# A change to a kernel

A Trainium2 kernel in Tile for eight cores. Each change is traced through the code before it is run; then its result is given, and at the end why.

## The inputs

From the reference program:

~~~python
D_MODEL = 2048
BATCH = 1
SEQ = 128
DEPTH = 2
DEC_BATCH = 1
DEC_SEQ = 512
PAST_LEN = 128
GRID_W = 64
N_DIR = 2
EPS = 1e-6
ROPE_BASE = 10000.0
GLA_HEADS = 6
GLA_DK = 64
GLA_DV = 128
GLA_WIDTH = GLA_HEADS * GLA_DV
GLA_QK_WIDTH = GLA_HEADS * GLA_DK
GLA_LORA = 16
GLA_CHUNK = 64
GLA_GATE_NORM = 16.0
GLA_LOG_DECAY_MIN = -1.0
CM_GROUPS = 4
CM_GROUP_DIM = 128
CM_WIDTH = CM_GROUPS * CM_GROUP_DIM
CM_CHUNK = 128
RW_HEADS = 12
RW_HEAD_DIM = 64
RW_WIDTH = RW_HEADS * RW_HEAD_DIM
RW_DECAY_LORA = 64
RW_ICLR_LORA = 64
RW_GN_EPS = 64e-5
MIX_WIDTH = GLA_WIDTH + CM_WIDTH + RW_WIDTH
SPLIT_SIZES = (GLA_QK_WIDTH, GLA_QK_WIDTH, GLA_WIDTH, GLA_WIDTH, GLA_LORA,
               CM_WIDTH, CM_WIDTH, CM_WIDTH,
               RW_WIDTH, RW_WIDTH, RW_WIDTH, RW_WIDTH, RW_DECAY_LORA, RW_ICLR_LORA)
IN_WIDTH = 7056
kernel_name = 'hybrid_gla_chunkmlp_rwkv7_dit_step'
_first_inputs = setup_float32
_narrow_inputs = setup_float32
~~~

The reference program's inputs, by name, type and shape, before any split over the cores:

~~~text
x_prompt: bfloat16 [1, 128, 2048]
x_sample: bfloat16 [1, 512, 2048]
state_gla: bfloat16 [1, 2, 2, 6, 64, 128]
state_rwkv: bfloat16 [1, 2, 2, 12, 64, 64]
c: bfloat16 [1, 2048]
c_ctx: bfloat16 [2048]
w_mod: bfloat16 [2, 2048, 6144]
b_mod: bfloat16 [2, 6144]
norm_w: bfloat16 [2, 2048]
w_in: bfloat16 [2, 2048, 7056]
w_out: bfloat16 [2, 2048, 2048]
gla_a2: bfloat16 [2, 2, 16, 384]
gla_a_bias: bfloat16 [2, 2, 384]
gla_norm_w: bfloat16 [2, 768]
cm_norm_w: bfloat16 [2, 512]
cm_ws: bfloat16 [2, 4, 128, 128]
cm_bs: bfloat16 [2, 4, 128]
rw_w0: bfloat16 [2, 2, 768]
rw_w2: bfloat16 [2, 2, 64, 768]
rw_a0: bfloat16 [2, 2, 768]
rw_a2: bfloat16 [2, 2, 64, 768]
rw_kk: bfloat16 [2, 768]
rw_ka: bfloat16 [2, 768]
rw_rk: bfloat16 [2, 12, 64]
rw_gn_w: bfloat16 [2, 768]
final_norm_w: bfloat16 [2048]
~~~

## The kernel

This version passes the check below. Parts that the changes do not touch are left out, as marked.

~~~python
import numpy as np
import ml_dtypes
from contextlib import ExitStack
from concourse import mybir
import concourse.bass as bass
ACT = mybir.ActivationFunctionType
ALU = mybir.AluOpType
BF = mybir.dt.bfloat16
F32 = mybir.dt.float32
I32 = mybir.dt.int32
NCORE = 8
T = 640
NT = 5
NCH = 10
C0 = float(np.exp(-0.5))
SEGS = ((0, 0, 128), (1, 128, 640))
HSEGS = (((0, 0, 128), (1, 128, 384)), ((1, 384, 640),))
HALF = ((0, 384), (384, 640))
TILES = (1, 2, 0, 3)
FW = (6, 7, 2, 3, 4, 5, 8, 9)
def input_shard_spec():
    return {}
def _consts():
# ... lines 24 to 50 left out
    mm = m % 64
# ... lines 52 to 60 left out
    row, col = t // 64, t % 64
# ... lines 62 to 78 left out
    return arr.astype(ml_dtypes.bfloat16), off
def kernel(tc, ins, outs):
    with ExitStack() as es:
        _build(es, tc, ins, outs)
def _build(es, tc, ins, outs):
    nc = tc.nc
    es.enter_context(nc.allow_low_precision(reason="bf16 data"))
    GR = [list(range(NCORE))]
# ... lines 87 to 90 left out
    big = es.enter_context(tc.sbuf_pool(name="bigs", bufs=1))
# ... lines 92 to 95 left out
    tp = es.enter_context(tc.sbuf_pool(name="tp", bufs=2))
# ... lines 97 to 100 left out
    def tab(vals):
        e = vals[0]
        slope = vals[1] - vals[0]
        if slope:
            e = e + slope * pid
        for j in range(1, 8):
            d = vals[j] - vals[j - 1] - slope
            if d:
                e = e + d * ((pid + (8 - j)) >> 3)
        return nc.s_assert_within(e, min(vals), max(vals), skip_runtime_bounds_check_because="a table over the 8 core indices") if not isinstance(e, int) else e
    def PB(w="R", dt=F32):
        return pb.tile([128, 1024 if dt == F32 else 2048], dt, name="pb" + w)
    def PS(dt=F32):
        return psm.tile([128, 512 if dt == F32 else 1024], dt, name="pst")
    def V(t, lo, n):
        return t[:, lo:lo + n]
    mm = nc.tensor.matmul
    arr, off = _consts()
    cdram = nc.inline_tensor(arr)
    CW = arr.shape[1]
    C = cst.tile([128, CW], BF, name="C")
    CE = off["cent"][0]
    nc.sync.dma_start(out=C[:, 0:CE], in_=cdram[:, 0:CE])
    def cc_(k, lo=0, n=None):
        o, w = off[k]
        return C[:, o + lo:o + (w if n is None else lo + n)]
    ident = cc_("ident")
# ... lines 128 to 135 left out
    MK = cst.tile([128, 4], F32, name="MK")
    R = list(range(8))
# ... lines 138 to 142 left out
    prm = cst.tile([128, 128], BF, name="prm")
    nc.vector.memset(prm[:], 0.0)
    ROW = {}
    rr = [0]
    def addrow(name, n, at=None):
        if at is not None:
            rr[0] = at
        ROW[name] = rr[0]
        rr[0] += n
        return ROW[name]
    def load_wmod(l, parts, r_=None):
        v = ins["w_mod"][l].rearrange("(kt p) n -> p kt n", p=128)
        r_ = {} if r_ is None else r_
        for s in parts:
            t = wm_p.tile([128, 16, 256], BF, name="wmod")
            nc.sync.dma_start(out=t[:], in_=v[:, :, bass.ds(256 * pid + 2048 * s, 256)])
            r_[s] = t
        return r_
    def two(v):
        return v.rearrange("r (a n) -> r a n", n=64)
    def pair_rows(v, r0, n):
        w = v.rearrange("r (g n) -> r g n", n=64)
        nc.sync.dma_start(out=prm[r0:r0 + n, :].rearrange("r (a n) -> r a n", a=2), in_=w[:, bass.ds(pid, 2, step=4), :])
    xin = st.tile([128, 2, T], BF, name="rh")[:].rearrange("p a b -> p (a b)").rearrange("p (t n) -> p t n", t=NT)
# ... lines 167 to 201 left out
    PR = cst.tile([128, 128], F32, name="PR")
    def after(ins, anchor):
        if anchor:
            tc.add_manual_dep(ins.ins, anchor[-1].ins.name,
                              mybir.DependencyInfo(mybir.DependencyClass.NoSync, mybir.DependencyReason.DATA),
                              reason="spread over the solve")
    def prm_t(lo, hi_, anchor=()):
        pp_ = PS(BF)
        after(nc.tensor.transpose(pp_[:, 0:hi_ - lo], prm[lo:hi_, :], ident[lo:hi_, lo:hi_]), anchor)
        nc.vector.tensor_copy(PR[:, lo:hi_], pp_[:, 0:hi_ - lo])
    prm_t(0, 32)
    def col(name, i=0):
        r = ROW[name] + i
        return PR[:, r:r + 1]
    t4 = [0, 0, 0, 0, 1, 1, 1, 1]
    oG = [0 if c < 6 else c - 5 for c in R]
    def offs(a, second):
        return tab([a + 64 * c for c in R]), tab(second)
    WSPEC = {
# ... lines 221 to 235 left out
    WORD = ["WA", "LO", "K", "R", "V", "QK", "GV", "RG", "GG"]
    def load_win(l, names, d=None, gate=None):
        v = ins["w_in"][l].rearrange("(kt p) n -> p kt n", p=128)
        d = {} if d is None else d
        for nm in names:
            t = wp.tile([128, 16, 16 if nm == "LO" else 128], BF, name="w" + nm)
# ... lines 242 to 250 left out
    def load_wout(l, gate=None):
        t = wp.tile([128, 8, 2, 256], BF, name="wout")
        v = ins["w_out"][l]
        if gate is not None:
            gate(t)
        cs = bass.ds(256 * pid, 256)
        nc.sync.dma_start(out=t[:, 0:6, 1, :], in_=v[0:768, cs].rearrange("(s p) n -> p s n", p=128))
        nc.sync.dma_start(out=t[:, 6:8, 1, :], in_=v[768:1024, cs].rearrange("(s p) n -> p s n", p=128))
        nc.sync.dma_start(out=t[0:64, :, 0, :], in_=v[1280:1792, cs].rearrange("(s p) n -> p s n", p=64))
        nc.sync.dma_start(out=t[64:128, 0:4, 0, :], in_=v[1024:1280, cs].rearrange("(s p) n -> p s n", p=64))
        nc.sync.dma_start(out=t[64:128, 4:8, 0, :], in_=v[1792:2048, cs].rearrange("(s p) n -> p s n", p=64))
        return t
    def load_small(l, eng):
        return load_small2(l, eng, load_small1(l, eng))
    def load_small1(l, eng):
        d = {}
        W2 = wp2.tile([128, 2, 128], BF, name="W2")
        A2 = wp2.tile([128, 2, 128], BF, name="A2")
# ... lines 269 to 276 left out
        GA2 = wp2.tile([128, 2, 64], BF, name="GA2")
# ... lines 278 to 282 left out
    def load_small2(l, eng, d):
        BSG = wp2.tile([128, 128], BF, name="BSG")
# ... lines 285 to 287 left out
        BSR = wp2.tile([128, 128], BF, name="BSR")
        eng.dma_start(out=BSR[:], in_=ins["cm_bs"][l, gR, :].to_broadcast([128, 128]))
        WS = t1p.tile([128, 2, 128], BF, name="WS")
        eng.dma_start(out=WS[:, 0, :], in_=ins["cm_ws"][l, gG, :, :].rearrange("a i j -> (a i) j"))
        eng.dma_start(out=WS[:, 1, :], in_=ins["cm_ws"][l, gR, :, :].rearrange("a i j -> (a i) j"))
        SI = t1p.tile([128, 2, 128], BF, name="SI")
# ... lines 294 to 297 left out
        SGI = wp2.tile([128, 128], BF, name="SGI")
# ... lines 299 to 303 left out
    def derive(l, d, anchor=()):
        derive1(l, d, anchor)
        derive2(l, d, anchor)
    def derive1(l, d, anchor=()):
        PC = wp2.tile([128, 16], F32, name="PC")
# ... lines 309 to 317 left out
        RKB = wp2.tile([128, 128], BF, name="RKB")
# ... lines 319 to 321 left out
    def derive2(l, d, anchor=()):
        WS, SI, BSG, BSR = d["WS"], d["SI"], d["BSG"], d["BSR"]
        p = PS(BF)
        WST = wp2.tile([128, 2, 128], BF, name="WST")
# ... lines 326 to 331 left out
        SIT = wp2.tile([128, 2, 128], BF, name="SIT")
# ... lines 333 to 336 left out
    xT = cst.tile([128, 2, T], F32, name="xT")
# ... lines 338 to 343 left out
    sc_t = cst.tile([128, 32], F32, name="sc_t")
    nc.scalar.activation(sc_t[:], PR[:, cr:cr + 32], ACT.Tanh, scale=0.5)
    nc.vector.tensor_scalar(sc_t[:], sc_t[:], 0.5, 0.5, ALU.mult, ALU.add)
    SC = cst.tile([128, 2, 16], BF, name="SC")
    nc.vector.tensor_tensor(SC[:].rearrange("p a k -> p (a k)"), sc_t[:], PR[:, cr:cr + 32], ALU.mult)
    MOD = [cst.tile([128, 6, 2], F32, name=f"mod{l}") for l in range(2)]
    def modulation(l, wmod, parts, alloc=lambda: PB("G")):
        M = MOD[l]
# ... lines 352 to 365 left out
    def rsqrt_small(ps, n, scale, eps, op=ALU.add):
        xs = tp.tile([128, 10], F32, name="rs_x")
        it = tp.tile([128, 10], I32, name="rs_i")
        y = tp.tile([128, 10], F32, name="rs_y")
        tt = tp.tile([128, 10], F32, name="rs_t")
# ... lines 371 to 379 left out
    def rsqrt_act(ps, n, scale, eps_ap):
        xs = tp.tile([128, 10], F32, name="rq_x")
        y = tp.tile([128, 10], F32, name="rq_y")
        nc.scalar.activation(xs[:, 0:n], ps, ACT.Sqrt, scale=scale, bias=eps_ap)
        nc.vector.reciprocal(y[:, 0:n], xs[:, 0:n])
        return y
    def stats(pieces, nh, rhs_n, which=None):
        p = PB(which) if which else PS()
        for t in range(NT):
            for i, (sq, rhs) in enumerate(pieces):
                mm(p[:, t * nh:(t + 1) * nh], lhsT=sq[:, t * 128:(t + 1) * 128], rhs=rhs,
                   start=i == 0, stop=i == len(pieces) - 1)
        return p[:, 0:NT * nh]
    def bcast(y, nh, which="R"):
        w = 128 // nh
        yb_ = tp.tile([128, 10], BF, name="ybf")
        nc.vector.tensor_copy(yb_[:, 0:NT * nh], y[:, 0:NT * nh])
        p = PB(which)
        for t in range(NT):
            for h in range(nh):
                mm(p[h * w:(h + 1) * w, t * 128:(t + 1) * 128], lhsT=yb_[:, t * nh + h:t * nh + h + 1].to_broadcast([128, w]),
                   rhs=ident, start=True, stop=True)
        return p[:, 0:T]
    def gather(dst, src, pat, tag):
        with tc.collective(replica_groups=GR, shared_outs=[dst], sems=1) as cc:
            (recv,) = cc.sems
            inc = cc.remote_dma_broadcast_einops(dst, src, remote_sem=recv, repeat=pat)
            cc.wait_inc(recv, inc, acquire=[dst])
    def rms(tag):
        sq = [sb("xsq0"), sb("xsq1")]
        for a, b in HALF:
            for j in range(2):
                nc.scalar.activation(sq[j][:, a:b], xT[:, j, a:b], ACT.Square)
        p = stats([(sq[0], cc_("ones", 0, 1)), (sq[1], cc_("ones", 0, 1))], 1, 1)
        mine = tp.tile([128, NT], F32, name="ssm")
        every = tp.tile([128, 8, NT], F32, name="sse")
        nc.vector.tensor_copy(mine[:], p)
        gather(every[:], mine[:], "R p j -> S p R j", tag)
        if tag == "r0":
            dum = tp.tile([128, 1], F32, name="dum")
            nc.scalar.activation(dum[:], sq[1][:, T - 1:T], ACT.Sqrt)
        return every
    def rms_b(every, gate=None):
        tot = tp.tile([128, NT], F32, name="sst")
        nc.vector.tensor_reduce(tot[:], every[:].rearrange("p r j -> p j r"), mybir.AxisListType.X, ALU.add)
        if gate is not None:
            gate(tot)
        y = rsqrt_act(tot[:], NT, 1.0 / 2048.0, EPS[:, 0:1])
        return bcast(y, 1)
    MT = cst.tile([128, 2, NCH, 128], BF, name="MT")
    nc.gpsimd.memset(MT[:], 0.0)
    SSB = cst.tile([128, 2, NCH, 128], BF, name="SSB")
    nc.gpsimd.memset(SSB[:, 1], 0.0)
    ZB = cst.tile([128, 128], BF, name="ZB")
    nc.gpsimd.memset(ZB[:], 0.0)
    SH = cst.tile([128, 2, 80], BF, name="SH")
    nc.gpsimd.memset(SH[:], 0.0)
    nc.gpsimd.memset(SH[64:65, 0, :], 1.0)
    nc.gpsimd.memset(SH[0:32, 1, :], 1.0)
    EPS = cst.tile([128, 2], F32, name="EPS")
    nc.gpsimd.memset(EPS[:, 0:1], 1e-6)
    nc.gpsimd.memset(EPS[:, 1:2], 64e-5)
    lnq = cst.tile([128, 1], F32, name="lnq")
    nc.gpsimd.memset(lnq[:], float(np.log(0.125)))
    hlast = []
    def make_h(l, M, bc, gate2=None):
        hT = big.tile([128, 8, 2, T], BF, name="xch")
        h = st.tile([128, 2, T], BF, name="OM")
        for j in range(2):
            tmp = sb("htmp", dt=F32) if j == 0 else sk("NG", (128, NCH, 128))[:].rearrange("p c n -> p (c n)").bitcast(F32)
            nc.vector.tensor_tensor(tmp[:], xT[:, j, :], bc, ALU.mult)
            for cd, a, b in SEGS:
                if j == 0:
                    nc.scalar.activation(h[:, j, a:b], tmp[:, a:b], ACT.Identity, scale=M[:, 2 + j, cd:cd + 1],
                                         bias=M[:, j, cd:cd + 1])
                else:
                    hlast.append(nc.vector.tensor_scalar(h[:, j, a:b], tmp[:, a:b], M[:, 2 + j, cd:cd + 1],
                                                         M[:, j, cd:cd + 1], ALU.mult, ALU.add))
        dum = tp.tile([128, 1], F32, name="dum")
        nc.scalar.activation(dum[:], h[:, 0, T - 1:T], ACT.Tanh)
        with tc.collective(replica_groups=GR, shared_outs=[hT[:]], sems=2) as cc:
            for j in range(2):
                cc.remote_dma_broadcast_einops(hT[:, :, j, :], h[:, j, :], remote_sem=cc.sems[j], repeat="R p f -> S p R f")
            for j in range(2):
                cc.wait_inc(cc.sems[j], 16, acquire=[hT[:, :, j, :]])
        if gate2 is not None:
            gate2(h)
        return hT, h
    KTO = list(range(0, 16, 2)) + list(range(1, 16, 2))
    def gproj(hT, w, n, which, step=4, anchor=()):
        p = PB(which)
        for i, kt in enumerate(KTO):
            for a, b in ((0, 512), (512, T)):
                m_ = mm(p[0:n, a:b], lhsT=w[:, kt, 0:n], rhs=hT[:, kt // 2, kt % 2, a:b], start=i == 0, stop=i == 15)
                if i % step == 0 and a == 0:
                    after(m_, anchor)
            if i % step == step - 1:
                yield
        return p[0:n, 0:T]
    def shp(t, shape):
        if len(shape) == 2:
            return t[:]
        if len(shape) == 3:
            return t[:].rearrange("p (a b) -> p a b", a=shape[1])
        return t[:].rearrange("p (a b c) -> p a b c", a=shape[1], b=shape[2])
    def sb(name, shape=(128, T), dt=BF):
        if dt == F32:
            return shp(rf.tile([128, T], F32, name="rf"), shape)
        return shp(roR.tile([128, T], BF, name="roR"), shape)
    def sg(name, shape=(128, T)):
        return shp(roG.tile([128, T], BF, name="roG"), shape)
    def sk(name, shape=(128, T), dt=BF):
        return st.tile(list(shape), dt, name=name)
    def acp(out, in_):
        nc.scalar.activation(out, in_, ACT.Copy)
    def vcp(out, in_):
        nc.vector.tensor_copy(out, in_)
    ps_ = [slice(0, 64), slice(64, 128)]
    tri = [cc_("tri", 256 * d, 256) for d in range(2)]
    def silu_gate(p, tg, g, o):
        nc.scalar.activation(tg, p, ACT.Tanh, scale=0.5)
        nc.scalar.activation(g, p, ACT.Copy, scale=0.5)
        nc.vector.scalar_tensor_tensor(o, tg, 1.0, g, ALU.add, ALU.mult)
    def cm(vT, sqs, wst, bs, nw, rows, vcols, vt, out, u):
        y = rsqrt_small(stats(sqs, 1, 1, "G"), NT, 1.0 / 128.0, 1e-6)
        yield
        p = PB("G", BF)
        for t in range(NT):
            nc.tensor.transpose(p[:, t * 128:(t + 1) * 128], vT[:, t * 128:(t + 1) * 128], ident)
        nc.vector.tensor_tensor(vt, p[:, 0:T].rearrange("p (t n) -> p t n", n=128),
                                y[:, 0:NT].unsqueeze(2).to_broadcast([128, NT, 128]), ALU.mult)
        yield
        p = PB("G")
        for t in range(NT):
            mm(p[rows, t * 128:(t + 1) * 128], lhsT=vt[:, t, vcols], rhs=wst, start=True, stop=True)
        nc.vector.scalar_tensor_tensor(out[rows, :].rearrange("p (t n) -> p t n", n=128),
                                       p[rows, 0:T].rearrange("p (t n) -> p t n", n=128), nw[rows, :],
                                       bs[rows, :].unsqueeze(1).to_broadcast([bs[rows, :].shape[0], NT, 128]),
                                       ALU.mult, ALU.add)
        nc.vector.tensor_tensor(out[rows, :], out[rows, :], u[rows, :], ALU.mult)
        yield
    hi = slice(64, 128)
    def layer(l, hT, h_own, W, S, M, wm, wm_next, mid=None, pre=None, gate=None):
        PC = S.get("PC")
        OMT = sk("OM", (128, 2, T))
        OM = [OMT[:, 0, :], OMT[:, 1, :]]
        SM = sk("SM", (128, 256))
        k, r, v, kkn, bon, rg = sk("k"), sk("r"), sk("v"), sk("kkn"), sk("bon"), sk("rg")
        ALS = sk("ALS", (128, 2, T))
        box = {}
        def run(g):
            while True:
                try:
                    next(g)
                except StopIteration as e:
                    return e.value
        def glgen():
            p = yield from gproj(hT, W["QK"], 128, "G")
            yield
            qk = sk("qk")
            acp(qk[:], p)
            p = PB("G")
            for t in range(NT):
# ... lines 543 to 545 left out
            ez = sg("ez")
            nc.scalar.activation(ez[:], p[:, 0:T], ACT.Exp, scale=-1.0)
            nc.scalar.activation(ez[:], ez[:], ACT.Ln, bias=1.0)
            la = sg("la", (128, NT, 128))
            nc.vector.tensor_scalar(la.rearrange("p t n -> p (t n)"), ez[:], -1.0 / 16.0, -1.0, ALU.mult, ALU.max)
            yield
            p = yield from gproj(hT, W["GV"], 128, "G")
            yield
            gv = sk("gv")
            acp(gv[:], p)
            VG = sg("VG", (128, NT, 128))
            p = PB("G")
# ... lines 558 to 562 left out
            eb, enb = sg("eb"), sg("enb")
            eg = sk("eg", (128, NCH), F32)
            pv = p[:, 0:T].rearrange("p (c i) -> p c i", i=64)
            for d in range(2):
# ... lines 567 to 608 left out
            KTT = sg("KTT", (128, NT, 128))
# ... lines 610 to 614 left out
            NG = sk("NG", (128, NCH, 128))
# ... lines 616 to 628 left out
            SG = sk("SG", (128, NCH, 128))
            for d in range(2):
                for first, n in ((0, 2), (2, 8)):
# ... lines 632 to 636 left out
                    else:
                        nc.gpsimd.tensor_copy(SG[ps_[d], order[0], :], S["SGI"][ps_[d], :])
                    for i, c in enumerate(order):
                        if i + 1 < n:
                            dst = SG[ps_[d], order[i + 1], :]
                        elif first == 0:
                            dst = SM[ps_[d], 128:256]
                        else:
                            continue
                        nc.vector.scalar_tensor_tensor(dst, SG[ps_[d], c, :], eg[ps_[d], c:c + 1], NG[ps_[d], c, :],
                                                       ALU.mult, ALU.add)
                    yield
            og, osq = sg("og"), sg("osq")
# ... lines 650 to 659 left out
            pv = p[:].rearrange("p (q x) -> p q x", q=2)[:, :, 0:320].rearrange("p q (t n) -> p t q n", n=64)
            vcp(og.rearrange("p (t q n) -> p t q n", q=2, n=64), pv)
            nc.scalar.activation(osq.rearrange("p (t q n) -> p t q n", q=2, n=64), pv, ACT.Square)
            yield
            y = rsqrt_small(stats([(osq, cc_("ones", 0, 1))], 1, 1, "G"), NT, 1.0 / 128.0, 1e-6)
            on = sg("on")
            nc.vector.scalar_tensor_tensor(on[:], og[:], PC[:, 6:7], bcast(y, 1, "G"), ALU.mult, ALU.mult)
# ... lines 667 to 669 left out
            yield
            cmg = sg("cmo")
            yield from cm(qk, [(sqv, cc_("ones", 0, 1))], S["WST"][:, 0, :], S["BSG"], PC[:, 7:8], slice(0, 128),
                          slice(0, 128), sg("cmvt", (128, NT, 128)), cmg, gv)
            nc.vector.tensor_tensor(on[:], on[:], cmg[:], ALU.add)
            while not box.get("GG"):
                next(rgn, None)
                yield
            nc.vector.tensor_tensor(OM[1], on[:], gg[:], ALU.mult)
            OT = big.tile([128, 8, 2, T], BF, name="xch")
            box["OT"] = OT
            gather(OT[:, :, 1, :], OM[1], "R p f -> S p R f", f"og{l}")
            yield
            sq1, sq2 = sg("cms1"), sg("cms2")
            nc.vector.tensor_tensor(sq1[hi, :], k[hi, :], k[hi, :], ALU.mult)
            nc.vector.tensor_tensor(sq2[hi, :], v[hi, :], v[hi, :], ALU.mult)
            yield
            cmo = sg("cmo2")
            yield from cm(k, [(sq1[hi, :], cc_("ones", 0, 1)[hi, :]), (sq2[hi, :], cc_("ones", 0, 1)[hi, :])],
                          S["WST"][:, 1, :], S["BSR"], PC[:, 5:6], hi, hi, sg("cmvt", (128, NT, 128)), cmo, r)
            box["cmo"] = cmo
            yield
            if wm_next is not None:
                modulation(l + 1, wm_next, (1,))
                yield
                derive(l + 1, late["S1"], anchor)
        gg = sk("gg")
        anchor = []
        def rgen():
            for nm, o in (("GG", gg), ("RG", rg)):
                p = yield from gproj(hT, W[nm], 128, "R", 2, anchor)
                yield
                silu_gate(p, sb("sgt"), sb("sgg"), o[:])
                box[nm] = True
                if nm == "GG":
                    nc.gpsimd.tensor_tensor(ks[:], ks[:], kd1[:], ALU.add)
                    nc.gpsimd.tensor_tensor(ks[:], r[:], ks[:], ALU.mult)
                else:
# ... lines 708 to 714 left out
        def fill(n=1):
            for _ in range(n):
                try:
                    next(gen)
                except StopIteration:
                    return False
            return True
# ... lines 722 to 734 left out
            def wa(j):
                for kt in range(j, 16, 2):
                    mm(pw[:, 0:80], lhsT=W["WA"][:, kt, :], rhs=hs8[:, kt // 2, kt % 2, :], start=kt == 0, stop=kt == 15)
# ... lines 738 to 762 left out
        if pre is not None:
            pre()
            PC = S["PC"]
        def wide(big_=False):
            if big_:
                p = PB()
                return [(p, 0, T)]
            return [(PS(), 0, 384), (PS(), 384, T)]
        def tmm(w, fn):
            for p, a, b in w:
                for t in range(a // 128, b // 128):
                    fn(p[:, t * 128 - a:t * 128 - a + 128], t)
        def w2(d, big_=False):
            w = wide(big_)
            tmm(w, lambda o, t: mm(o, lhsT=ALS[0:65, 0, t * 128:(t + 1) * 128], rhs=S["W2"][0:65, d, :], start=True, stop=True))
            tw = sb("tw", dt=F32)
            lw = sb("lw", (128, NT, 128))
            lwf = lw.rearrange("p t n -> p (t n)")
            for p, a, b in w:
                nc.scalar.activation(tw[:, a:b], p[:, 0:b - a], ACT.Tanh, scale=0.5)
            nc.vector.tensor_scalar(lwf, tw[:], -0.5 * C0, -0.5 * C0, ALU.mult, ALU.add)
            return lw
        def a2(d, big_=False):
            w = wide(big_)
            ti, kf = sb("ti"), sb("kf")
            for p, a, b in w:
                for c, e in ((a, min(b, 512)), (512, b)) if b - a > 512 else ((a, b),):
                    mm(p[:, c - a:e - a], lhsT=S["A2"][64:128, d, :], rhs=ALS[64:128, 1, c:e], start=True, stop=True)
            for p, a, b in w:
                nc.scalar.activation(ti[:, a:b], p[:, 0:b - a], ACT.Tanh, scale=0.5, bias=PC[:, 2 + d:3 + d])
            nc.vector.tensor_scalar(kf[:], ti[:], PC[:, 0:1], PC[:, 1:2], ALU.mult, ALU.add)
            nc.vector.tensor_scalar(ti[:], ti[:], -0.5, -0.5, ALU.mult, ALU.add)
            nc.vector.tensor_tensor(kf[:], k[:], kf[:], ALU.mult)
            return ti, kf
        AR, BT, KT, EE = [], [], [], []
        ARA = sk("ar", (128, 2, 2, T))
        def cumi(d, lw, big_=False):
            w = wide(big_)
            tmm(w, lambda o, t: mm(o, lhsT=lw[:, t, :], rhs=tri[d][:, 0:128], start=True, stop=True))
            eL, eN = sb("eL"), sb("eN")
            ee = sk(f"ee{d}", (128, NCH), F32)
            e0 = 63 if d == 0 else 0
            for p, a, b in w:
                nc.scalar.activation(eN[:, a:b], p[:, 0:b - a], ACT.Exp, scale=-1.0)
                nc.scalar.activation(eL[:, a:b], p[:, 0:b - a], ACT.Exp)
                nc.scalar.activation(ee[:, a // 64:b // 64], p[:, 0:b - a].rearrange("p (c i) -> p c i", i=64)[:, :, e0], ACT.Exp)
            EE.append(ee)
            return eL, eN
        def cume(d, lw, big_=False):
            w = wide(big_)
            tmm(w, lambda o, t: mm(o, lhsT=lw[:, t, :], rhs=tri[d][:, 128:256], start=True, stop=True))
            eP = sb("eP")
            for p, a, b in w:
                nc.scalar.activation(eP[:, a:b], p[:, 0:b - a], ACT.Exp)
            return eP
        def prod(d, ti, kd, eL, eN, eP):
            nc.vector.tensor_tensor(ti[:], kkn[:], ti[:], ALU.mult)
            nc.vector.tensor_tensor(ti[:], ti[:], eN[:], ALU.mult)
            ar = ARA[:, d]
            nc.vector.tensor_tensor(ar[:, 0, :], kkn[:], eP[:], ALU.mult)
            kt_ = sb("kt")
            nc.vector.tensor_tensor(kt_[:], kd[:], eN[:], ALU.mult)
            nc.vector.tensor_tensor(ar[:, 1, :], r[:], eL[:], ALU.mult)
            AR.append(ar); BT.append(ti); KT.append(kt_)
        vcp(r[:], pr)
        vbox = []
        def vgen():
            p = yield from gproj(hT, W["V"], 128, "G", 2)
            vbox.append(p)
        vg = vgen()
        def pv(n_):
            for _ in range(n_):
                next(vg, None)
        with tc.manual_schedule(engines={mybir.EngineType.PE}):
# ... lines 837 to 856 left out
            VT = sk("VT", (128, NT, 128))
# ... lines 858 to 862 left out
        IK = [(ti0, kd0), (ti1, kd1)]
        ks = IK[0][1]
        kd1 = IK[1][1]
        MA = [sk(f"ma{t}", (128, 2, 2, 320)) for t in range(NT)]
        X = [sk(f"x{t}", (128, 4, 128)) for t in range(NT)]
        TOK = [sk(f"tok{t}", (128, 2, 2, 128)) for t in range(NT)]
        TTs = [sk(f"tt{t}", (128, 4, 64)) for t in range(NT)]
        QNs = [sk(f"qn{t}", (128, 4, 2, 64)) for t in range(NT)]
        rh = sk("rh", (128, 2, T))
# ... lines 872 to 897 left out
        def stV(t):
            p = PS()
            for d in range(2):
                for h in range(2):
                    u = d * 2 + h
                    for q in range(2):
                        mm(p[ps_[q], u * 64:(u + 1) * 64], lhsT=MA[t][ps_[q], d, h, 128:192],
                           rhs=VT[ps_[q], t, h * 64:(h + 1) * 64], start=True, stop=True)
            acp(X[t][:, :, 64:128], p[:, 0:256].rearrange("p (u n) -> p u n", u=4))
        def stR(t, i):
            if i == 1:
                mav = MA[t][:].rearrange("p d h n -> p (d h) n")
                Q = [[mav[ps_[q], u, 256:320] for u in range(4)] for q in range(2)]
                QT = [[mav[ps_[q], u, 0:64] for u in range(4)] for q in range(2)]
            else:
                Q = [[QNs[t][ps_[q], u, 0, :] for u in range(4)] for q in range(2)]
                QT = [[QNs[t][ps_[q], u, 1, :] for u in range(4)] for q in range(2)]
# ... lines 915 to 935 left out
        def stX(t):
            p = PS()
            for u in range(4):
                for q in range(2):
                    mm(p[ps_[q], u * 128:(u + 1) * 128], lhsT=TTs[t][ps_[q], u, :], rhs=X[t][ps_[q], u, :], start=True, stop=True)
            acp(X[t][:].rearrange("p u n -> p (u n)"), p[:, 0:512])
# ... lines 942 to 960 left out
        SS = sk("SS", (128, 2, NCH, 64))
        SF = sk("SF", (128, 2, 64))
        def ss_init():
            for d in range(2):
                nc.gpsimd.memset(SS[:, d, d, :], 0.0)
                for h in range(2):
                    nc.gpsimd.tensor_copy(SS[ps_[h], d, 9 if d else 6, :], S["SIT"][ps_[h], d, h * 64:(h + 1) * 64])
        yp = []
        def yp0():
            for wh, w in (("R", 192), ("G", 128)):
                ypt = PB(wh)
                yp.append([ypt[:, 0:512], ypt[:, 512:1024]])
                for q in range(2):
                    mm(yp[-1][q][:, 0:w], lhsT=ZB[:], rhs=cc_("cos", 0, w), start=True, stop=False)
        def yps(t, q):
            e = t // 3
            return yp[e][q][:, (t - 3 * e) * 64:(t - 3 * e) * 64 + 64]
        def intra(t):
            for d in range(2):
                for a in range(2):
                    for h in range(2):
                        for q in range(2):
                            ph = yps(t, q)[ps_[h], :]
                            if a == 0:
                                mm(ph, lhsT=X[t][ps_[q], 2 * d + h, 64:128], rhs=MA[t][ps_[q], d, h, 64:128],
                                   start=False, stop=False)
                            else:
                                mm(ph, lhsT=VT[ps_[q], t, h * 64:(h + 1) * 64], rhs=MA[t][ps_[q], d, h, 192:256],
                                   start=False, stop=False)
        def inter(c):
            cs = slice(c * 64, c * 64 + 64)
            for d in range(2):
                if c == d:
                    continue
                w_ = S["SIT"][:, d, :] if c == (9 if d else 6) else SSB[:, d, c, :]
                mm(yps(c // 2, c % 2), lhsT=w_, rhs=rh[:, d, cs], start=False, stop=d == 1 and c in (2, 5, 6, 9))
        def spre(sp):
            pp_ = [PS(), PS()]
            for p in pp_:
                mm(p[:, 0:64], lhsT=ZB[:], rhs=ZB[:, 0:64], start=True, stop=False)
            for a in range(2):
                for h in range(2):
                    for p, (d, c, _) in zip(pp_, sp):
                        t, q = c // 2, c % 2
                        mm(p[ps_[h], 0:64], lhsT=TOK[t][ps_[q], d, a, h * 64:(h + 1) * 64],
                           rhs=VT[ps_[q], t, h * 64:(h + 1) * 64] if a else X[t][ps_[q], 2 * d + h, 64:128],
                           start=False, stop=False)
            return pp_
        def smt(p, d, c, dst):
            mm(p[:, 0:64], lhsT=MT[:, d, c, :], rhs=SS[:, d, c, :], start=False, stop=True)
            if dst is None:
# ... lines 1012 to 1018 left out
            elif d == 0:
                nc.gpsimd.tensor_tensor(SSB[:, d, dst, :].rearrange("p (a n) -> p a n", a=2),
                                        SS[:, d, dst, :].unsqueeze(1).to_broadcast([128, 2, 64]),
                                        cc_("bo").rearrange("p (a n) -> p a n", a=2), ALU.mult)
            else:
                for h in range(2):
                    acp(SSB[ps_[h], d, dst, h * 64:(h + 1) * 64], SS[ps_[h], d, dst, :])
        def lat(i):
            return [(0, FW[i], FW[i + 1]), (1, FW[7 - i], FW[6 - i])]
# ... lines 1028 to 1032 left out
        def scan_steps(a, b):
            for i in range(a, b):
                while len(pres) < min(len(steps), i + 1):
                    pres.append(spre(steps[len(pres)]))
                for (d, c, dst), p in zip(steps[i], pres[i]):
                    smt(p, d, c, dst)
                if i + 1 < min(len(steps), b):
                    pres.append(spre(steps[i + 1]))
                work[i]()
# ... lines 1042 to 1054 left out
                run(rgn)
                ss_init()
                yp0()
                scan_steps(0, 2)
        while fill(1):
            pass
        nc.gpsimd.tensor_tensor(bon[hi, :], bon[hi, :], box["cmo"][hi, :], ALU.add)
        nc.gpsimd.tensor_tensor(bon[:], bon[:], rg[:], ALU.mult)
        scan_steps(2, len(steps))
        dum = tp.tile([128, 1], F32, name="dum")
        nc.scalar.activation(dum[:], SS[:, 1, 8, 0:1], ACT.Square)
        nc.scalar.activation(dum[:], dum[:], ACT.Sqrt)
        yb, ysq, yn = sb("yb"), sb("ysq"), sb("yn")
        OT = box["OT"]
        for e, (a, b) in enumerate(HALF):
            for q in range(2):
                (acp if q else vcp)(yb[:, a:b].rearrange("p (t q n) -> p t q n", q=2, n=64)[:, :, q, :],
                                    yp[e][q][:, 0:(b - a) // 2].rearrange("p (t n) -> p t n", n=64))
            pc = PS()
            mm(pc[:, 0:b - a], lhsT=cc_("cent"), rhs=yb[:, a:b], start=True, stop=True)
            nc.scalar.activation(ysq[:, a:b], pc[:, 0:b - a], ACT.Square)
            nc.vector.scalar_tensor_tensor(yn[:, a:b], pc[:, 0:b - a], PC[:, 4:5], rg[:, a:b], ALU.mult, ALU.mult)
            nt = (b - a) // 128
            p = PS()
            for t in range(nt):
                mm(p[:, 2 * t:2 * t + 2], lhsT=ysq[:, a + t * 128:a + t * 128 + 128], rhs=cc_("ones2"), start=True, stop=True)
            y = rsqrt_act(p[:, 0:2 * nt], 2 * nt, 1.0 / 64.0, EPS[:, 1:2])
            yb_ = tp.tile([128, 10], BF, name="ybf")
            nc.vector.tensor_copy(yb_[:, 0:2 * nt], y[:, 0:2 * nt])
            p = PS()
            for t in range(nt):
                for h in range(2):
                    mm(p[ps_[h], t * 128:(t + 1) * 128], lhsT=yb_[:, t * 2 + h:t * 2 + h + 1].to_broadcast([128, 64]),
                       rhs=ident, start=True, stop=True)
            nc.vector.tensor_tensor(yn[:, a:b], p[:, 0:b - a], yn[:, a:b], ALU.mult)
            nc.vector.tensor_tensor(OM[0][:, a:b], yn[:, a:b], bon[:, a:b], ALU.add)
        with tc.collective(replica_groups=GR, shared_outs=[OT[:, :, 0, :]], sems=2) as cc:
            for e, (a, b) in enumerate(HALF):
                cc.remote_dma_broadcast_einops(OT[:, :, 0, a:b], OM[0][:, a:b], remote_sem=cc.sems[e], repeat="R p f -> S p R f")
            for e, (a, b) in enumerate(HALF):
                cc.wait_inc(cc.sems[e], 16, acquire=[OT[:, :, 0, a:b]])
        pf = [PS(), PS()]
        for h in range(2):
            for d in range(2):
                mm(pf[h][ps_[h], d * 64:(d + 1) * 64], lhsT=SF[ps_[h], d, :], rhs=ident[ps_[h], h * 64:(h + 1) * 64],
                   start=True, stop=True)
        for h in range(2):
            acp(SM[ps_[h], 0:128], pf[h][ps_[h], 0:128])
        SA = sk("ar", (128, 2, 2, T))[:].rearrange("p a b c -> p (a b c)")[:, 0:2048].rearrange("p (r n) -> p r n", r=8)
        gather(SA, SM[:], "R p n -> S p R n", f"s{l}")
        for d in range(2):
            nc.sync.dma_start(out=outs[3][0, l, d, 0:8].rearrange("h v k -> v h k"), in_=SA[0:64, :, d * 64:(d + 1) * 64])
            nc.sync.dma_start(out=outs[3][0, l, d, 8:12].rearrange("h v k -> v h k"), in_=SA[64:128, 4:8, d * 64:(d + 1) * 64])
            nc.sync.dma_start(out=outs[2][0, l, d].rearrange("h k v -> k h v"), in_=SA[ps_[d], 0:6, 128:256])
        po = []
        for wh in "RG":
            p = PB(wh)
            po.append([p[:, 0:512], p[:, 512:1024]])
        def oproj(sl, e):
            a, b = HALF[e]
            for j in range(2):
                for kt in range(8):
                    m_ = mm(po[e][j][:, 0:b - a], lhsT=wout[:, kt, sl, j * 128:(j + 1) * 128], rhs=OT[:, kt, sl, a:b],
                            start=sl == 1 and kt == 0, stop=sl == 0 and kt == 7)
                    if kt == 0 and sl == 1:
                        after(m_, anchor)
        oproj(1, 0)
        oproj(1, 1)
        for e in range(2):
            oproj(0, e)
            for j in range(2):
                for cd, a, b in HSEGS[e]:
                    o = a - HALF[e][0]
                    nc.vector.scalar_tensor_tensor(xT[:, j, a:b], po[e][j][:, o:o + b - a], M[:, 4 + j, cd:cd + 1],
                                                   xT[:, j, a:b], ALU.mult, ALU.add)
    win0, wmod1, late = {}, {}, {}
    S0 = {}
    every = rms("r0")
    prm_t(32, 64)
    modulation(0, wmod0, (0, 1), PS)
    def gate2(h):
        def gate(t):
            if len(t.shape) == 2:
                vcp(t[0:1, CE:CE + 1], h[0:1, 1, T - 1:T])
            elif t.shape[2] > 16:
                vcp(t[0:1, 0, 0:128:64], h[0:1, 1, T - 2:T])
            else:
                vcp(t[0:1, 0, 0:1], h[0:1, 1, T - 1:T])
        for nm in ("WA", "LO", "R"):
            load_win(0, [nm], win0, gate)
        S0.update(load_small1(0, nc.sync))
    def gate4(t):
        e = t.shape[2]
        def gate(w):
            if len(w.shape) == 2:
                vcp(w[0:1, CE:CE + 1], t[0:1, 1, e - 1:e])
            else:
                vcp(w[0:1, 0, 0:128:64], t[0:1, 1, e - 2:e])
        load_win(0, ["V"], win0, gate)
        load_small2(0, nc.sync, S0)
        gate(C)
        nc.sync.dma_start(out=C[:, CE:CW], in_=cdram[:, CE:CW])
        for nm in WORD[5:]:
            load_win(0, [nm], win0, gate)
        late["wout0"] = load_wout(0)
        load_wmod(0, (2,), wmod0)
        load_wmod(1, (0,), wmod1)
        late["S1"] = load_small(1, nc.sync)
        load_wmod(1, (1,), wmod1)
        late["win1"] = {}
        load_win(1, ["WA"], late["win1"], gate)
        load_win(1, ["LO"], late["win1"], lambda w: vcp(w[0:1, 0, 0:1], t[0:1, 1, e - 1:e]))
        load_win(1, WORD[2:], late["win1"])
        load_wmod(1, (2,), wmod1)
    def gateK(t):
        load_win(0, ["K"], win0, lambda w: vcp(w[0:1, 0, 0:128:64], t[0:1, 0:2]))
        nc.sync.dma_start(out=MK[:], in_=mkd[bass.ds(pid, 1), :, :].rearrange("a p c -> (a p) c"))
        late_params()
    hT0, h0 = make_h(0, MOD[0], rms_b(every, gateK), gate2)
    layer(0, hT0, h0, win0, S0, MOD[0], wmod0, wmod1, lambda: prm_t(64, 128), lambda: derive1(0, S0), gate4)
    def gate3(h):
        late["wout1"] = load_wout(1, lambda t: vcp(t[:, :, :, 0], h[:, 1, T - 16:T].rearrange("p (a b) -> p a b", a=8)))
    hT1, h1 = make_h(1, MOD[1], rms_b(rms("r1")), gate3)
    layer(1, hT1, h1, late["win1"], late["S1"], MOD[1], wmod1, None)
    bc = rms_b(rms("f"))
    yT = sk("OM", (128, 2, T))
    for j in range(2):
        nc.vector.scalar_tensor_tensor(yT[:, j, :], xT[:, j, :], col("final", j), bc, ALU.mult, ALU.mult)
    yt = sk("rh", (128, 2, T))[:].rearrange("p a b -> p (a b)").rearrange("p (t n) -> p t n", t=NT)
    for j in range(2):
        p = PS(BF)
        for t in range(NT):
            nc.tensor.transpose(p[:, t * 128:(t + 1) * 128], yT[:, j, t * 128:(t + 1) * 128], ident)
        nc.any.tensor_copy(yt[:, :, j * 128:(j + 1) * 128], p[:, 0:T].rearrange("p (t n) -> p t n", n=128))
    YA = big.tile([128, 8, NT, 256], BF, name="xch")
    gather(YA[:], yt, "R p t n -> S p R t n", "y")
    nc.sync.dma_start(out=outs[0][0].rearrange("p (s n) -> p s n", s=8), in_=YA[:, :, 0, :])
    for t in range(4):
        nc.sync.dma_start(out=outs[1][0, TILES[t] * 128:(TILES[t] + 1) * 128, :].rearrange("p (s n) -> p s n", s=8), in_=YA[:, :, t + 1, :])
~~~

## The check

Each version is built for the chip and then run in the instruction-level simulator with its race detector on. The run must end, and the outputs must be finite and agree with the reference within bounds. A version can fail by a data race, a semaphore race, a deadlock, NaN or inf, wrong values, a read of memory that it has not written, or a refusal by the build. The simulator fills memory that was never written with NaN and refuses most reads of bytes that still belong to an earlier tile. Tile gives a tile its slot at its first write; tiles of one tag take their slots in the order in which the code first writes them, while other ready work may be reordered; a deadlock over slots is found when the kernel is built. The race detector takes semaphore waits and drains, with what follows from them, as order. Queue order serves between TensorE's matmuls and transposes, except in the row-tile case below; on another engine it does not order a compute instruction's write after an earlier compute instruction's read, whatever the distance. It also counts as data races, when nothing orders them, two engines on one PSUM bank and 32-partition quadrant, reads included; two matmuls from different row tiles of one tiling mode into one bank and quadrant; and two Pool instructions in which different Q7 cores both read or both write the same 16 partitions, the cores being counted from each operand's start partition. A wait on an engine's compute instruction covers its earlier compute instructions. Most reads of SBUF or PSUM bytes last written under another tensor's name are refused, padding included.

## Change 1, to the kernel above

~~~diff
--- before.py
+++ after.py
@@ -442,8 +442,9 @@
     lnq = cst.tile([128, 1], F32, name="lnq")
     nc.gpsimd.memset(lnq[:], float(np.log(0.125)))
     hlast = []
+    XW = 8 * NT * 258
     def make_h(l, M, bc, gate2=None):
-        hT = big.tile([128, 8, 2, T], BF, name="xch")
+        hT = big.tile([128, XW], BF, name="xch")[:, 0:16 * T].rearrange("p (r a f) -> p r a f", r=8, a=2)
         h = st.tile([128, 2, T], BF, name="OM")
         for j in range(2):
             tmp = sb("htmp", dt=F32) if j == 0 else sk("NG", (128, NCH, 128))[:].rearrange("p c n -> p (c n)").bitcast(F32)
@@ -457,7 +458,7 @@
                                                          M[:, j, cd:cd + 1], ALU.mult, ALU.add))
         dum = tp.tile([128, 1], F32, name="dum")
         nc.scalar.activation(dum[:], h[:, 0, T - 1:T], ACT.Tanh)
-        with tc.collective(replica_groups=GR, shared_outs=[hT[:]], sems=2) as cc:
+        with tc.collective(replica_groups=GR, shared_outs=[hT], sems=2) as cc:
             for j in range(2):
                 cc.remote_dma_broadcast_einops(hT[:, :, j, :], h[:, j, :], remote_sem=cc.sems[j], repeat="R p f -> S p R f")
             for j in range(2):
@@ -519,7 +520,7 @@
         nc.vector.tensor_tensor(out[rows, :], out[rows, :], u[rows, :], ALU.mult)
         yield
     hi = slice(64, 128)
-    def layer(l, hT, h_own, W, S, M, wm, wm_next, mid=None, pre=None, gate=None):
+    def layer(l, hT, h_own, W, S, M, wm, wm_next, mid=None, pre=None, gate=None, post=None):
         PC = S.get("PC")
         OMT = sk("OM", (128, 2, T))
         OM = [OMT[:, 0, :], OMT[:, 1, :]]
@@ -676,7 +677,7 @@
                 next(rgn, None)
                 yield
             nc.vector.tensor_tensor(OM[1], on[:], gg[:], ALU.mult)
-            OT = big.tile([128, 8, 2, T], BF, name="xch")
+            OT = big.tile([128, XW], BF, name="xch")[:, 0:16 * T].rearrange("p (r a f) -> p r a f", r=8, a=2)
             box["OT"] = OT
             gather(OT[:, :, 1, :], OM[1], "R p f -> S p R f", f"og{l}")
             yield
@@ -1061,6 +1062,19 @@
         nc.gpsimd.tensor_tensor(bon[hi, :], bon[hi, :], box["cmo"][hi, :], ALU.add)
         nc.gpsimd.tensor_tensor(bon[:], bon[:], rg[:], ALU.mult)
         scan_steps(2, len(steps))
+        pf = [PS(), PS()]
+        for h in range(2):
+            for d in range(2):
+                mm(pf[h][ps_[h], d * 64:(d + 1) * 64], lhsT=SF[ps_[h], d, :], rhs=ident[ps_[h], h * 64:(h + 1) * 64],
+                   start=True, stop=True)
+        for h in range(2):
+            acp(SM[ps_[h], 0:128], pf[h][ps_[h], 0:128])
+        SA = sk("ar", (128, 2, 2, T))[:].rearrange("p a b c -> p (a b c)")[:, 0:2048].rearrange("p (r n) -> p r n", r=8)
+        gather(SA, SM[:], "R p n -> S p R n", f"s{l}")
+        for d in range(2):
+            nc.sync.dma_start(out=outs[3][0, l, d, 0:8].rearrange("h v k -> v h k"), in_=SA[0:64, :, d * 64:(d + 1) * 64])
+            nc.sync.dma_start(out=outs[3][0, l, d, 8:12].rearrange("h v k -> v h k"), in_=SA[64:128, 4:8, d * 64:(d + 1) * 64])
+            nc.sync.dma_start(out=outs[2][0, l, d].rearrange("h k v -> k h v"), in_=SA[ps_[d], 0:6, 128:256])
         dum = tp.tile([128, 1], F32, name="dum")
         nc.scalar.activation(dum[:], SS[:, 1, 8, 0:1], ACT.Square)
         nc.scalar.activation(dum[:], dum[:], ACT.Sqrt)
@@ -1093,19 +1107,6 @@
                 cc.remote_dma_broadcast_einops(OT[:, :, 0, a:b], OM[0][:, a:b], remote_sem=cc.sems[e], repeat="R p f -> S p R f")
             for e, (a, b) in enumerate(HALF):
                 cc.wait_inc(cc.sems[e], 16, acquire=[OT[:, :, 0, a:b]])
-        pf = [PS(), PS()]
-        for h in range(2):
-            for d in range(2):
-                mm(pf[h][ps_[h], d * 64:(d + 1) * 64], lhsT=SF[ps_[h], d, :], rhs=ident[ps_[h], h * 64:(h + 1) * 64],
-                   start=True, stop=True)
-        for h in range(2):
-            acp(SM[ps_[h], 0:128], pf[h][ps_[h], 0:128])
-        SA = sk("ar", (128, 2, 2, T))[:].rearrange("p a b c -> p (a b c)")[:, 0:2048].rearrange("p (r n) -> p r n", r=8)
-        gather(SA, SM[:], "R p n -> S p R n", f"s{l}")
-        for d in range(2):
-            nc.sync.dma_start(out=outs[3][0, l, d, 0:8].rearrange("h v k -> v h k"), in_=SA[0:64, :, d * 64:(d + 1) * 64])
-            nc.sync.dma_start(out=outs[3][0, l, d, 8:12].rearrange("h v k -> v h k"), in_=SA[64:128, 4:8, d * 64:(d + 1) * 64])
-            nc.sync.dma_start(out=outs[2][0, l, d].rearrange("h k v -> k h v"), in_=SA[ps_[d], 0:6, 128:256])
         po = []
         for wh in "RG":
             p = PB(wh)
@@ -1127,6 +1128,8 @@
                     o = a - HALF[e][0]
                     nc.vector.scalar_tensor_tensor(xT[:, j, a:b], po[e][j][:, o:o + b - a], M[:, 4 + j, cd:cd + 1],
                                                    xT[:, j, a:b], ALU.mult, ALU.add)
+            if post is not None:
+                post(e)
     win0, wmod1, late = {}, {}, {}
     S0 = {}
     every = rms("r0")
@@ -1175,19 +1178,50 @@
     def gate3(h):
         late["wout1"] = load_wout(1, lambda t: vcp(t[:, :, :, 0], h[:, 1, T - 16:T].rearrange("p (a b) -> p a b", a=8)))
     hT1, h1 = make_h(1, MOD[1], rms_b(rms("r1")), gate3)
-    layer(1, hT1, h1, late["win1"], late["S1"], MOD[1], wmod1, None)
-    bc = rms_b(rms("f"))
-    yT = sk("OM", (128, 2, T))
-    for j in range(2):
-        nc.vector.scalar_tensor_tensor(yT[:, j, :], xT[:, j, :], col("final", j), bc, ALU.mult, ALU.mult)
-    yt = sk("rh", (128, 2, T))[:].rearrange("p a b -> p (a b)").rearrange("p (t n) -> p t n", t=NT)
-    for j in range(2):
-        p = PS(BF)
-        for t in range(NT):
-            nc.tensor.transpose(p[:, t * 128:(t + 1) * 128], yT[:, j, t * 128:(t + 1) * 128], ident)
-        nc.any.tensor_copy(yt[:, :, j * 128:(j + 1) * 128], p[:, 0:T].rearrange("p (t n) -> p t n", n=128))
-    YA = big.tile([128, 8, NT, 256], BF, name="xch")
-    gather(YA[:], yt, "R p t n -> S p R t n", "y")
-    nc.sync.dma_start(out=outs[0][0].rearrange("p (s n) -> p s n", s=8), in_=YA[:, :, 0, :])
-    for t in range(4):
-        nc.sync.dma_start(out=outs[1][0, TILES[t] * 128:(TILES[t] + 1) * 128, :].rearrange("p (s n) -> p s n", s=8), in_=YA[:, :, t + 1, :])
+    NW = 258
+    fin = {}
+    def post(e):
+        a, b = HALF[e]
+        t0, t1 = a // 128, b // 128
+        nt = t1 - t0
+        if e == 0:
+            fin["yT"] = sk("OM", (128, 2, T))
+            fin["sq"] = [sb("xsq0"), sb("xsq1")]
+            fin["yt"] = sk("ar", (128, 2, 2, T))[:].rearrange("p a b c -> p (a b c)")[:, 0:NT * NW].rearrange("p (t n) -> p t n", n=NW)
+        yT, sq, yt = fin["yT"], fin["sq"], fin["yt"]
+        p, ps = PS(BF), PS()
+        for j in range(2):
+            nc.vector.tensor_scalar(yT[:, j, a:b], xT[:, j, a:b], col("final", j), None, ALU.mult)
+            nc.scalar.activation(sq[j][:, a:b], xT[:, j, a:b], ACT.Square)
+            for t in range(t0, t1):
+                o = (j * nt + t - t0) * 128
+                nc.tensor.transpose(p[:, o:o + 128], yT[:, j, t * 128:(t + 1) * 128], ident)
+        for t in range(t0, t1):
+            for j in range(2):
+                mm(ps[:, t - t0:t - t0 + 1], lhsT=sq[j][:, t * 128:(t + 1) * 128], rhs=cc_("ones", 0, 1), start=j == 0, stop=j == 1)
+        for j in range(2):
+            (vcp if j else acp)(yt[:, t0:t1, j * 128:(j + 1) * 128],
+                                p[:, j * nt * 128:(j + 1) * nt * 128].rearrange("p (t n) -> p t n", n=128))
+        vcp(yt[:, t0:t1, 256:257], ps[:, 0:nt].unsqueeze(2))
+        nc.vector.tensor_tensor(yt[:, t0:t1, 257:258], ps[:, 0:nt].unsqueeze(2), yt[:, t0:t1, 256:257], ALU.subtract)
+    layer(1, hT1, h1, late["win1"], late["S1"], MOD[1], wmod1, None, post=post)
+    yt = fin["yt"]
+    YA = big.tile([128, XW], BF, name="xch")[:].rearrange("p (r t n) -> p r t n", r=8, n=NW)
+    TH = [(a // 128, b // 128) for a, b in HALF]
+    with tc.collective(replica_groups=GR, shared_outs=[YA], sems=2) as cc:
+        for e, (a, b) in enumerate(TH):
+            cc.remote_dma_broadcast_einops(YA[:, :, a:b, :], yt[:, a:b, :], remote_sem=cc.sems[e], repeat="R p t n -> S p R t n")
+        for e, (a, b) in enumerate(TH):
+            cc.wait_inc(cc.sems[e], 16, acquire=[YA[:, :, a:b, :]])
+    for e, (a, b) in enumerate(TH):
+        n = b - a
+        tot = tp.tile([128, NT], F32, name="sst")
+        nc.vector.tensor_reduce(tot[:, 0:n], YA[:, :, a:b, 256:258].rearrange("p r t o -> p t r o"),
+                                mybir.AxisListType.XY, ALU.add)
+        y = rsqrt_act(tot[:, 0:n], n, 1.0 / 2048.0, EPS[:, 0:1])
+        for t in range(a, b):
+            v_ = YA[:, :, t, 0:256]
+            nc.vector.tensor_scalar(v_[:, 0:5], v_[:, 0:5], y[:, t - a:t - a + 1], None, ALU.mult)
+            nc.scalar.activation(v_[:, 5:8], v_[:, 5:8], ACT.Copy, scale=y[:, t - a:t - a + 1])
+            dst = outs[0][0] if t == 0 else outs[1][0, TILES[t - 1] * 128:(TILES[t - 1] + 1) * 128, :]
+            nc.sync.dma_start(out=dst.rearrange("p (s n) -> p s n", s=8), in_=v_)
~~~

### Trace

1. The hunks, in the diff's order.
   - (a) `XW = 8 * NT * 258` is new, and `hT` becomes a view of a `[128, XW]` tile of tag `xch` (pool `big`, `bufs=1`).
   - (b) `shared_outs=[hT]` takes the view.
   - (c) `layer` gains `post`.
   - (d) `OT` gets the same view as `hT`.
   - (e) The `pf`/`SM`/`SA` block moves from after the OT collective to just after `scan_steps(2, len(steps))`. It touches tag `pst`, tag `ar`, one collective and six output DMAs per layer.
   - (f) `post(e)` is called after each half's `xT` update.
   - (g) The tail is replaced. `rms("f")` goes. Tags `OM`, `roR`, `ar`, `pst`, `xch`, `sst`, `rq_x` and `rq_y` are used, with a two-semaphore collective, in-place scaling and five output DMAs.

2. Shapes of `xch`. XW = 8·5·258 = 10320 elements and 16·T = 10240. The view `[:, 0:10240]` splits as r=8, a=2, f=640, so `hT[:, kt // 2, kt % 2, a:b]` keeps its meaning. Growth is 80 elements, or 160 bytes per partition, in one slot. Pool totals are partly left out, so no sum can be formed.
   Are the 80 trailing elements read unwritten? `hT` and `OT` read only the view. `YA` uses all 10320 elements, and its two broadcasts write `YA[:, :, 0:3, :]` and `YA[:, :, 3:5, :]`, which together cover every r, t and n. Each `YA` read follows the waits. That closes coverage.

3. Slot order of `xch`: hT0, OT0, hT1, OT1, YA. YA's first write waits for OT1's last reader, `oproj(0, 1)`. That reader depends on no YA byte, so no cycle forms. Peers write YA remotely, and the collective's ready signals cover a peer still reading its OT, as between hT and OT.

4. Moved block. `SF` is written by `smt` when `dst is None` (lines partly left out). All steps end with `scan_steps(2, len(steps))`, which precedes the block. `SM[:, 128:256]` comes from glgen, and `while fill(1)` drains that generator earlier. So every SM column is written before `gather(SA, SM[:], ...)`.
   Does `SA = sk("ar", ...)` now take the slot while ARA is still wanted? AR's consumers are the solve stages. Every line after the new position is printed up to the end of `layer`, and none names AR, ARA or `ar`. Tile makes SA's first write wait for ARA's accessors, so the earlier place is sound.

5. PSUM for the moved block. `pf` takes two `pst` tiles. h=0 writes partitions 0-63 from row tile 0 into its own tile, and h=1 writes 64-127 from row tile 64 into the other. Two live tiles never share a bank, so the row tiles do not meet. `spre` already needs four `pst` tiles at once (the current pair and the next pair). After the scan those are released, while `yp` sits in the separate R and G tiles. The two `pf` tiles have room.

6. Collective order. Each core now issues og, s, OT half, where it was og, OT half, s. All cores run the same program, so the order agrees everywhere. Does s wait on anything that waits on the OT collective? Its source needs SF and SM and its destination needs ARA released; neither depends on `OM[0]`. The output DMAs read SA after `gather`'s `wait_inc` with `acquire=[dst]`. No wait is lost with the old position: the next SM and `ar` tiles are ordered by their slots.

7. `post(0)`: a=0, b=384, t0=0, t1=3, nt=3. `xT[:, j, 0:384]` was just written by `HSEGS[0]`, which covers 0-128 and 128-384. `post(1)` covers 384-640, with t0=3, t1=5, nt=2, after `HSEGS[1]`.
   `p = PS(BF)` has 1024 columns. The last transpose in `post(0)` starts at (1·3+2)·128 = 640 and ends at 768; in `post(1)` the last ends at 512. It is one bank with even, contiguous runs, which the Trainium skill gives as the form where a 2-byte transpose lands each element at its own address.

8. Does the shared bank of `p` collide? PE writes both j halves, then `acp` (ScalarE) reads j=0 and `vcp` (VectorE) reads j=1 of the same bank. The Trainium skill says that two engines in one bank and quadrant collide, reads included. Tile's bank tracker serializes any same-bank pair of two engines within one tensor, and both are reads of tensor `p`. They are ordered.

9. `ps`: for each t, j=0 has `start`, j=1 has `stop`, and then the next column begins. With t=0, column 0 is complete before column 1's `start` clears the bank's bits; the data stays. At t=2, column 2 does the same. `vcp` rounds the sum to bf16 in column 256, and the subtraction writes the remainder in 257. That subtraction has one PSUM input and one SBUF input on VectorE, with `[128, nt, 1]` on all three operands. Legal.

10. `yt`, `yT`, `sq`. `yt` takes tag `ar` after SA: 5·258 = 1290 elements out of 2560. Its first write waits for SA's six DMA reads. `yT` takes `OM`; OMT's readers are the og and OT broadcasts, whose completion does not need `post`. `sq` holds two `roR` tiles across both halves, and `oproj(0, 1)` allocates none, so nothing queues behind them. The second half writes disjoint columns. `post(0)` writes yt columns 0:128, 128:256, 256 and 257 for t 0-2, and `post(1)` the same for t 3-4, so the broadcast source is complete.
   `post(0)` and `post(1)` take two `pst` tiles each, which fits four, and `po` remains in R and G.

11. Final collective. Semaphore e counts one broadcast from each core and is waited on at 16, as in the two-semaphore collectives of `make_h` and the OT exchange, which carry runs of 640, 384 and 256 elements. Shape has not changed that count there. Here the halves have 3·258 and 2·258 elements per partition, each on its own semaphore.

12. Statistics. `YA[:, :, 0:3, 256:258]` becomes `p t r o` = [128, 3, 8, 2], reduced over XY to `tot[:, 0:3]`; then n=2 for the other half. The sum of 8 cores' hi+lo pairs is the whole row's sum of squares, and `scale=1.0 / 2048.0` with `EPS[:, 0:1]` matches the removed `rms_b`. Tokens lie on partitions in yt, so `y[:, t - a:t - a + 1]` is the right per-partition factor. `sst`, `rq_x` and `rq_y` have two buffers, one per half.

13. In-place scaling. At t=0, `v_[:, 0:5]` is [128, 5, 256] on VectorE and `v_[:, 5:8]` is [128, 3, 256] on ScalarE: disjoint bytes, each with output equal to input. Neither touches columns 256:258, so the reduction is not overwritten. Is ScalarE Copy with a `[128,1]` scale legal? The Trainium skill says scale may be a per-partition pointer; for Copy it notes only special operand handling. No printed line refuses it.
    `tensor_scalar` with `None` and one operator omits only the second operation. The DMA of `v_` reads both engines' writes, which Tile makes it await. Destinations: t=0 goes to `outs[0]`, t=1 to tile 1, t=4 to tile 3, as in the removed loop, which used `TILES[t]` for `t + 1`.

14. Numerics. x·final is rounded to bf16 before the fp32 factor and rounded once more after. The old path rounded the factor itself to bf16 in `bcast`. The error stays of bf16 size.

15. Weighing. No race, cycle or unwritten read was found. The riskiest new access is the reuse of tag `ar`, by SA earlier and then by `yt`; the slot waits on ARA's and SA's readers close it. Residual doubts are the pointer scale on Copy and the unseen pool total with 160 bytes more. The forecast is a pass.

Verdict before the run: it passes the check (chance of passing: 85 in 100).

### Result

The version passed the check.

## Why change 1 passed

A near version produced NaN or inf:

~~~text
concourse.bass_interp.WorkerFailure: Worker process crashed during simulation: 1 (exit code 1), 3 (exit code 1), 4 (exit code 1), 5 (exit code 1), 7 (exit code 1), 8 (exit code 1)
Worker 1 raised bass_rust.NonfiniteError: ar_5353 has 1 nan elements, 0.0010093669250645996%
(The other workers' errors are in this exception's `raised`, and on stderr.)
~~~

From that version to this one:

~~~diff
--- before.py
+++ after.py
@@ -1203,5 +1203,6 @@
             (vcp if j else acp)(yt[:, t0:t1, j * 128:(j + 1) * 128],
                                 p[:, j * nt * 128:(j + 1) * nt * 128].rearrange("p (t n) -> p t n", n=128))
-        vcp(yt[:, t0:t1, 256:258].bitcast(F32), ps[:, 0:nt].unsqueeze(2))
+        vcp(yt[:, t0:t1, 256:257], ps[:, 0:nt].unsqueeze(2))
+        nc.vector.tensor_tensor(yt[:, t0:t1, 257:258], ps[:, 0:nt].unsqueeze(2), yt[:, t0:t1, 256:257], ALU.subtract)
     layer(1, hT1, h1, late["win1"], late["S1"], MOD[1], wmod1, None, post=post)
     yt = fin["yt"]
@@ -1216,6 +1217,6 @@
         n = b - a
         tot = tp.tile([128, NT], F32, name="sst")
-        nc.vector.tensor_reduce(tot[:, 0:n], YA[:, :, a:b, 256:258].bitcast(F32).rearrange("p r t o -> p (t o) r"),
-                                mybir.AxisListType.X, ALU.add)
+        nc.vector.tensor_reduce(tot[:, 0:n], YA[:, :, a:b, 256:258].rearrange("p r t o -> p t r o"),
+                                mybir.AxisListType.XY, ALU.add)
         y = rsqrt_act(tot[:, 0:n], n, 1.0 / 2048.0, EPS[:, 0:1])
         for t in range(a, b):
~~~

The easiest place to break was the pair of columns 256:258 that carries each token's sum of squares through a bf16 tile. In this version `vcp(yt[:, t0:t1, 256:257], ...)` rounds the sum to bf16, and the `ALU.subtract` line stores the remainder, also as a bf16 number. Both are finite for any sum short of the very top of the fp32 range, where rounding to bf16 would overflow, and `AxisListType.XY` adds the two columns over the 8 cores.

The near version wrote the fp32 sum through `.bitcast(F32)`, so one of the two columns holds the sum's low 16 bits. As bf16 these are arbitrary, and a pattern whose exponent bits are all ones with a nonzero mantissa is NaN: 254 of 65536 patterns.

The message names tensor `ar_5353`, the tag of `yt`, and one NaN element at 0.00100937%. One element in 128 · 3 · 258 = 99072 gives exactly that share, which is the shape of `yt[:, 0:3, :]`, the source of the first final broadcast. The instruction is not named, so that broadcast is the likely place of the check.

The rule, from the message, is that a non-finite element stops the run when an instruction such as this broadcast reads the tile under its own dtype. The near version was not run on a chip; the code shows only a plain move of those bytes.

The trace in hindsight. The forecast was right. Step 9 decided it: it describes the rounded sum and its remainder as bf16 values, and step 12 adds them, though neither asks what raw fp32 halves would do.

Step 5 is false in "`spre` already needs four `pst` tiles at once": in `scan_steps`, `smt` on the current pair is written before the next `spre`, so the printed order needs two. Step 10's "which fits four" leans on that, and the `psm` pool's size is not printed.

Step 4 rests on left-out lines for `gen`, the `SF` write and ARA's readers. The pass settles, for the build and simulator, step 13's pointer scale on Copy, the 160 bytes of growth and the `pst` room.

To carry over. When fp32 values are packed into a bf16 tile for an exchange, check what every half-word is under the tile's own dtype, because the simulator's finiteness check read the tile as bf16 here; a rounded value plus its remainder stays finite where raw bits need not.
